# A change to a kernel

A Trainium2 kernel in raw Bass. Each change is traced through the code before it is run; then its result is given, and at the end why.

## The inputs

From the reference program:

~~~python
D_MODEL = 1024
BATCH = 1
SEQ = 256
DEPTH = 2
DEC_BATCH = 1
DEC_SEQ = 512
PAST_LEN = 128
GRID_W = 64
HEAD_DIM = 64
AXIAL_DIM = HEAD_DIM // 2
GQA_HEADS = 8
GQA_KV_HEADS = 2
GQA_GROUP = GQA_HEADS // GQA_KV_HEADS
DIFF_HEADS = 4
DIFF_V_DIM = 2 * HEAD_DIM
GQA_Q = GQA_HEADS * HEAD_DIM
GQA_KV = GQA_KV_HEADS * HEAD_DIM
DIFF_QK = DIFF_HEADS * 2 * HEAD_DIM
DIFF_V = DIFF_HEADS * DIFF_V_DIM
MIX_WIDTH = GQA_Q + DIFF_V
IN_WIDTH = GQA_Q + 2 * GQA_KV + 2 * DIFF_QK + DIFF_V
SPLITS = (GQA_Q, GQA_Q + GQA_KV, GQA_Q + 2 * GQA_KV, GQA_Q + 2 * GQA_KV + DIFF_QK, GQA_Q + 2 * GQA_KV + 2 * DIFF_QK)
D_FF = ((8 * D_MODEL + 3 * 256 - 1) // (3 * 256)) * 256
ROPE_THETA = 10000.0
Q_BLOCK = 128
NORM_EPS = 1e-6
DIFF_NORM_EPS = 1e-5
kernel_name = "hybrid_gqa_axial_diffattn_encoder"
_drawn_inputs = setup_inputs
def setup_inputs(seed: int = 0) -> dict:
    key = jax.random.key(seed)
    ks = jax.random.split(key, 18)
    f32 = jnp.float32
    def gain(k, shape):
        return 1.0 + 0.02 * jax.random.normal(k, shape, f32)
    return {
        "x_prompt": jax.random.normal(ks[0], (BATCH, SEQ, D_MODEL), f32),
        "x_sample": jax.random.normal(ks[1], (DEC_BATCH, DEC_SEQ, D_MODEL), f32),
        "w_in": jax.random.normal(ks[2], (DEPTH, D_MODEL, IN_WIDTH), f32) * D_MODEL ** -0.5,
        "w_out": jax.random.normal(ks[3], (DEPTH, MIX_WIDTH, D_MODEL), f32) * MIX_WIDTH ** -0.5,
        "attn_norm": gain(ks[4], (DEPTH, D_MODEL)),
        "gqa_q_norm": gain(ks[5], (DEPTH, HEAD_DIM)),
        "gqa_k_norm": gain(ks[6], (DEPTH, HEAD_DIM)),
        "diff_lambda_q1": 0.1 * jax.random.normal(ks[7], (DEPTH, HEAD_DIM), f32),
        "diff_lambda_k1": 0.1 * jax.random.normal(ks[8], (DEPTH, HEAD_DIM), f32),
        "diff_lambda_q2": 0.1 * jax.random.normal(ks[9], (DEPTH, HEAD_DIM), f32),
        "diff_lambda_k2": 0.1 * jax.random.normal(ks[10], (DEPTH, HEAD_DIM), f32),
        "diff_sub_norm": gain(ks[11], (DEPTH, DIFF_V_DIM)),
        "ffn_norm": gain(ks[12], (DEPTH, D_MODEL)),
        "w_gate_up": jax.random.normal(ks[13], (DEPTH, D_MODEL, 2 * D_FF), f32) * D_MODEL ** -0.5,
        "w_down": jax.random.normal(ks[14], (DEPTH, D_FF, D_MODEL), f32) * D_FF ** -0.5,
        "final_norm": gain(ks[15], (D_MODEL,)),
    }
def setup_inputs(seed=0):
    import zlib
    import numpy as np
    out = dict(_drawn_inputs(seed))
    spreads = {}
    factors = {'gqa_q_norm': 8.0,
     'gqa_k_norm': 8.0,
     'diff_lambda_q2': 4.136,
     'diff_sub_norm': 3.656,
     'ffn_norm': 3.2,
     'final_norm': 2.842}
    for name, (base, spread) in spreads.items():
        noise = np.random.default_rng([zlib.crc32(name.encode()), seed]).standard_normal(out[name].shape)
        drawn = base * np.exp(spread * noise) if base else spread * noise
        out[name] = __import__('jax').numpy.asarray(drawn.astype(out[name].dtype))
    for name, factor in factors.items():
        out[name] = (out[name] * factor).astype(out[name].dtype)
    return out
~~~

## The kernel

This version passes the check below. Parts that the changes do not touch are left out, as marked.

~~~python
import concourse.bass as bass
from concourse import mybir
from contextlib import ExitStack
F32 = mybir.dt.float32
F32R = mybir.dt.float32r
BF16 = mybir.dt.bfloat16
F16 = mybir.dt.float16
ALU = mybir.AluOpType
ACT = mybir.ActivationFunctionType
AX = mybir.AxisListType
P = 128
D = 1024
KT = D // P
T_PROMPT, T_SAMPLE = 2, 4
T = T_PROMPT + T_SAMPLE
TOK = T * P
HALF_TOK = TOK // 2
# ... lines 18 to 32 left out
SPLIT_CHUNKS = CHUNKS_IN + 6
# ... lines 34 to 43 left out
GROUPS = [2, 4, 4, 4, 4, 4]
FIRST = [sum(GROUPS[:_g]) for _g in range(len(GROUPS))]
LAST_G = len(GROUPS) - 1
assert sum(GROUPS) == FT
GROUP = 4
SEVEN = [_g for _g in range(LAST_G) if GROUPS[_g] == 4]
PLAIN = [_j for _g in range(len(GROUPS)) if _g not in SEVEN for _j in range(FIRST[_g], FIRST[_g] + GROUPS[_g])]
# ... lines 51 to 53 left out
T1, T2, T3, T4 = range(4)
# ... lines 55 to 59 left out
def group_before(j):
    return FIRST.index(j) - 1 if j and j in FIRST else None
def width(g):
    return 14 if g in SEVEN else 2 * GROUPS[g]
# ... lines 64 to 88 left out
def slots(j):
    if j % 2 == 0:
        return 2, 3
    return (1, 0) if group_before(j - 1) in SEVEN else (0, 1)
# ... lines 93 to 111 left out
for _j in range(FT):
# ... lines 113 to 115 left out
    if _g in SEVEN:
# ... lines 117 to 132 left out
for _g in SEVEN:
    for _i, (_b, _t) in enumerate([(B11, None), (B11, T1), (B11, T2), (B22, None), (B12, T3), (B21, None), (B21, T4)]):
        for _k in range(2):
            _r = seven_operand(_g, _i, _k)
            SOURCE[_r] = (DOWN_BUFFER[_b], ("down", _g, _b), _k * COLS, None)
            if _t is not None:
                DOWN_MADE[_r] = 4 * SEVEN.index(_g) + _t
for _g, _n in enumerate(GROUPS):
    for _c in range(2):
        for _k in range(0 if _g in SEVEN else _n):
# ... lines 143 to 146 left out
for _r in range(down_operand(LAST_G, 0, 0)):
    _last = any(_r == down_operand(_g, _c, _n - 1) for _g, _n in enumerate(GROUPS) if _g not in SEVEN for _c in range(2))
    _seven = any(_r == seven_operand(_g, _i, 1) for _g in SEVEN for _i in range(7))
    USED_AT.append((USED_AT[-1] if USED_AT else 0) + (T if _last else 3 if _seven else 0 if _r == OUT_R - 1 else 1))
ADDED_AT = [4 * T + sum(21 if _h in SEVEN else 2 * T for _h in range(_g)) for _g in range(len(GROUPS) + 1)]
FIRST_AT = {PRODUCT_1[_j] + (2 if group_before(_j - 1) in SEVEN else 0): _j for _j in range(2, FT)}
# ... lines 153 to 170 left out
def build(nc, x_prompt, x_sample, w_in, w_out, gqa_q_norm, gqa_k_norm, lam_vectors, sub_gains, gains, w_gate_up,
          w_down, ident_c, rope_c, laminit_c, y_prompt, y_sample):
    ctx = ExitStack()
    with ctx:
# ... lines 175 to 180 left out
            def at(self, l, k):
                return l * self.per + (self.credit + 1 + k)
# ... lines 183 to 240 left out
        with ExitStack() as ffn:
# ... lines 242 to 249 left out
            with ExitStack() as sevens:
                act_raw = sb("act_raw", [P, GROUP, TOK], F32, sevens)
                act_sum = sb("act_sum", [P, 2, HALF_TOK], F32, sevens)
# ... lines 253 to 277 left out
        def act_quarter(half, second):
            return act_raw[:, 2 * second:2 * second + 2, half * HALF_TOK:(half + 1) * HALF_TOK]
        def part_source(i):
            return [act_quarter(0, 0), act_sum[:, :, :], act_quarter(0, 0), act_sum[:, :, :], act_quarter(1, 0),
                    act_quarter(0, 1), act_quarter(1, 1)][i]
# ... lines 283 to 311 left out
        w_lo_done = Signal("w_lo_done", SPLIT_CHUNKS)
# ... lines 313 to 370 left out
        down_t = Signal("down_t", 4 * len(SEVEN))
        first_sum = Signal("first_sum", len(SEVEN))
        later_sums = Signal("later_sums", 3 * len(SEVEN))
        part_hi_done = Signal("part_hi_done", 7 * len(SEVEN))
        part_lo_done = Signal("part_lo_done", 7 * len(SEVEN))
# ... lines 376 to 410 left out
        def loaded(l, s, what):
            return (l * len(LOADS[s]) + (LOADS[s].index(what) + 1)) * 16
        def down_added(g, c, t):
            return ADDED_AT[g] + c * T + down_order(c).index(t)
# ... lines 415 to 418 left out
        def tile_left(l, j):
            if j in PLAIN:
                return actT_lo_done.sem, actT_lo_done.at(l, PLAIN.index(j))
# ... lines 422 to 428 left out
        def at(i, n=1):
            return bass.ds(i, n)
# ... lines 431 to 442 left out
        def _(sp):
            load_x(sp, 0)
            sp.dma_start(ident[:, :], ident_c).then_inc(ident_loaded.sem, 16)
            def load(l, n, src, k, cols):
# ... lines 447 to 450 left out
                elif n >= RAW:
                    sp.wait_ge(w_lo_done.sem, w_lo_done.at(l, n - RAW))
                sp.dma_start(w_raw[n % RAW][:, :].rearrange("p (k c) -> p k c", k=k),
                             src.rearrange("l p k c -> (l p) k c")).then_inc(w_loaded[n % RAW].sem, 16)
            def load_tile(l, j):
                for u in range(2):
# ... lines 457 to 459 left out
                    elif j == 1:
                        sp.wait_ge(w_lo_done.sem, w_lo_done.at(l, SPLIT_CHUNKS - RAW + u))
                    elif group_before(j - 1) in SEVEN:
                        g = group_before(j - 1)
                        if u:
                            sp.wait_ge(down_t.sem, down_t.at(l, 4 * SEVEN.index(g) + T4))
# ... lines 466 to 489 left out
            def load_seven(l, g):
                f0 = FIRST[g]
                for b, kk, c in ((B22, 2, 1), (B11, 0, 0), (B12, 0, 1), (B21, 2, 0)):
                    s = DOWN_BUFFER[b]
                    if b == B22 and g == SEVEN[0]:
# ... lines 495 to 501 left out
                    else:
                        sp.wait_ge(ff_lo.sem, ff_lo.at(l, seven_operand(g, 3, 1)))
                        sp.wait_ge(down_t.sem, down_t.at(l, 4 * SEVEN.index(g) + T3))
# ... lines 505 to 507 left out
            for l in range(L):
# ... lines 509 to 512 left out
                        n += 1
                        if l == 0 and n <= RAW:
                            for t in ((3,), (4, 5))[n - 1]:
                                load_x(sp, t)
                for kk, c in ((0, 0), (2, 0), (0, 1), (2, 1), (4, 0), (6, 0), (4, 1), (6, 1)):
                    load(l, n, wout[at(l), :, kk:kk + 2, c * COLS:(c + 1) * COLS], 2, COLS)
                    n += 1
                for j in range(FT):
                    load_tile(l, j)
                    if group_before(j) in SEVEN:
                        load_seven(l, group_before(j))
                    elif group_before(j) is not None:
                        load_down(l, group_before(j))
                load_down(l, LAST_G)
            for t in range(T):
                dst = y_prompt[0, t * P:(t + 1) * P, :] if t < T_PROMPT else \
                    y_sample[0, (t - T_PROMPT) * P:(t - T_PROMPT + 1) * P, :]
                sp.wait_ge(h_ready.sem, h_ready.at(L, t))
                sp.dma_start(dst, h_row[:, t % 3, :]).then_inc(y_stored[t % 3].sem, 16)
            for s in range(3):
# ... lines 533 to 542 stand in the diff
                pool.dma_start(sub_all[:, :], sub_gains).then_inc(const_loaded.sem, 16)
                pool.dma_start(rope[:, :, :, :], rope_c).then_inc(const_loaded.sem, 16)
            pool.memset(neg_half[:, :], -0.5).then_inc(pool_consts.sem, 1)
            pool.memset(eps_col[:, :], EPS).then_inc(pool_consts.sem, 1)
            def inverse_rms(l, e, sums, sums_ready, mean, mean_ready, out, out_ready, eps):
                pool.wait_ge(sums_ready.sem, sums_ready.at(l, e))
                pool.tensor_tensor(mean, sums, eps, ALU.add).then_inc(mean_ready.sem, 1)
                pool.wait_ge(mean_ready.sem, mean_ready.at(l, e))
                pool.tensor_tensor(out, mean, neg_half[:, 0:out.shape[1]], ALU.pow).then_inc(out_ready.sem, 1)
            def row_rms(l, m, t):
                e = T + POS[t] if m else t
                c = slice(t, t + 1)
                inverse_rms(l, e, ss[:, c], ss_done, ms[:, c], ms_done, rstd[:, c], rstd_done, eps_col[:, 0:1])
# ... lines 556 to 563 stand in the diff
                pool.tensor_tensor(r2[:, 0:COLS], r2[:, COLS:D], r1[:, 0:COLS], ALU.subtract).then_inc(s34_done.sem, 1)
            def fourth_row(l, p):
                r1 = h_rows[:, p, :]
                pool.wait_ge(block_tr.sem, block_tr.at(l, EVENT[A12, p]))
                pool.tensor_tensor(r1[:, COLS:D], r1[:, COLS:D], r1[:, 0:COLS],
                                   ALU.subtract).then_inc(s34_done.sem, 1)
            def first_combinations(l, j):
                gs, us = slots(j)
                gate, up = raw_of(gs), raw_of(us)
                pool.wait_ge(ff_loaded[us].sem, loaded(l, us, ("up", j)))
                pool.wait_ge(ff_lo.sem, ff_lo.at(l, operand(j, 1)))
                pool.tensor_tensor(gate[:, 0:COLS], up[:, 0:COLS], gate[:, 0:COLS],
                                   ALU.subtract).then_inc(t_done.sem, 1)
                pool.wait_ge(t_done.sem, t_done.at(l, combination(j, 0)))
                pool.tensor_tensor(up[:, 0:COLS], up[:, COLS:2 * COLS], up[:, 0:COLS],
                                   ALU.subtract).then_inc(t_done.sem, 1)
            def second_combinations(l, j):
                gs, us = slots(j)
                gate, up = raw_of(gs), raw_of(us)
                pool.wait_ge(ff_lo.sem, ff_lo.at(l, operand(j, 5)))
                pool.tensor_tensor(gate[:, 0:COLS], up[:, COLS:2 * COLS], gate[:, 0:COLS],
                                   ALU.subtract).then_inc(t_done.sem, 1)
                pool.wait_ge(t_done.sem, t_done.at(l, combination(j, 2)))
# ... lines 587 to 606 stand in the diff
                pool.wait_ge(qk_hi_done.sem, qk_hi_done.at(l, p * 4 + (2 * part + i)))
                pool.tensor_tensor(lo[:, cols], one(qkT[:, at(b), cols]), hi[:, cols].bitcast(F32),
                                   ALU.subtract).then_inc(qk_split.sem, 1)
            def split_both(l, p, part, i, b):
                cols = PARTS[part]
                hi = (q_hi, k_hi)[i]
                pool.wait_ge(scores_done.sem, scores_done.at(l, ((p - 1) * T + (5 if part else 1)) * 2 + 1))
                pool.tensor_copy(hi[:, cols], one(qkT[:, at(b), cols])).then_inc(qk_hi_done.sem, 1)
                split_low(l, p, part, i, b)
            def chunk_low(l, n):
                pool.wait_ge(w_hi_done.sem, w_hi_done.at(l, n))
                pool.tensor_tensor(w_lo[n % SPLIT][:, :], w_raw[n % RAW][:, :], w_hi[n % SPLIT][:, :].bitcast(F32),
                                   ALU.subtract).then_inc(w_lo_done.sem, 1)
            def split_chunk(l, n):
                pool.wait_ge(w_loaded[n % RAW].sem, (l * (CHUNKS // RAW) + n // RAW + 1) * 16)
                pool.wait_ge(USED[n - SPLIT][0].sem, USED[n - SPLIT][0].at(l, USED[n - SPLIT][1]))
                pool.tensor_copy(w_hi[n % SPLIT][:, :], w_raw[n % RAW][:, :]).then_inc(w_hi_done.sem, 1)
                chunk_low(l, n)
            def head_rms(l, p, t):
                c = slice(t, t + 1)
                inverse_rms(l, (p - 4) * T + t, oss[:, c], oss_done, oms[:, c], oms_done, orstd[:, c], orstd_done,
                            eps_row[:, c])
                pool.wait_ge(orstd_done.sem, orstd_done.at(l, (p - 4) * T + t))
                pool.wait_ge(o_taken.sem, o_taken.at(l, (p - 4) * T + t))
                pool.tensor_scalar(mix[:, t, :], mix[:, t, :], orstd[:, c], None, ALU.mult).then_inc(mix_diff.sem, 1)
# ... lines 632 to 637 stand in the diff
                for g in range(2):
                    heads = PROJ[g][3]
                    for t in range(T):
                        e = g * T + t
                        b = t % 2
                        if e >= 2:
                            pool.wait_ge(scaled.sem, scaled.at(l, e - 2))
                        inverse_rms(l, e, hss[:, b, 0:heads], hss_done, hms[:, b, 0:heads], hms_done,
                                    hrstd[:, b, 0:heads], hrstd_done, eps_col[:, 0:heads])
                for part in range(2):
                    split_low(l, 0, part, 0, 0)
                    split_low(l, 0, part, 1, 8)
                for p in range(4):
                    for part in range(2):
                        split_both(l, p + 1, part, 0, p + 1)
                        split_both(l, p + 1, part, 1, 8 + (p + 1) // 2 if p < 3 else 10)
                    if p < 2:
                        split_chunk(l, CHUNKS_IN + p)
                for p in range(4, PAIRS):
                    for t in range(T):
                        head_rms(l, p, t)
                        if p == 5 and t in (3, 4):
                            chunk_low(l, CHUNKS_IN + t - 1)
                        if t in (0, 2) and p < PAIRS - 1:
                            split_low(l, p + 1, t // 2, 0, p + 1)
                            split_low(l, p + 1, t // 2, 1, p + 7)
                row_rms(l, 1, 0)
                row_rms(l, 1, 1)
                row_rms(l, 1, 3)
                third_row(l, 0)
                row_rms(l, 1, 4)
                fourth_row(l, 0)
                third_row(l, 1)
                row_rms(l, 1, 2)
                fourth_row(l, 1)
                first_combinations(l, 0)
                row_rms(l, 1, 5)
                first_combinations(l, 1)
# ... lines 676 to 685 stand in the diff
            norm(L, 0)
        @block.scalar
        def _(act):
            def high(l, n0, turn, used, event):
                act.wait_ge(w_loaded[n0 % RAW].sem, (l * (CHUNKS // RAW) + (turn + 1)) * 16)
                if used is not None:
                    act.wait_ge(used.sem, used.at(l, event))
                act.activation(w_hi[n0 % SPLIT][:, :], w_raw[n0 % RAW][:, :], ACT.Copy).then_inc(w_hi_done.sem, 1)
            def high_at(l, n):
                if n < SPLIT:
                    used, event = (last_used, n - len(LAST_USED)) if l else (None, 0)
                else:
                    used, event = USED[n - SPLIT]
                high(l, n, (n if n < CHUNKS_IN + 4 else n + 2) // RAW, used, event)
            def output_high(l, r):
                n = CHUNKS_IN + 4 + r // 2
                act.wait_ge(w_loaded[n % RAW].sem, (l * (CHUNKS // RAW) + n // RAW + 1) * 16)
                act.activation(ring_of(r)[0], w_raw[n % RAW][:, r % 2 * COLS:(r % 2 + 1) * COLS],
                               ACT.Copy).then_inc(ff_hi.sem, 1)
            def operand_high(l, r):
                s, what, off, made = SOURCE[r]
                act.wait_ge(ff_loaded[s].sem, loaded(l, s, what))
                if made is not None:
                    act.wait_ge(t_done.sem, t_done.at(l, made))
                if r in DOWN_MADE:
                    act.wait_ge(down_t.sem, down_t.at(l, DOWN_MADE[r]))
                if r < RING - 1:
                    act.wait_ge(late_used.sem, late_used.at(l, r - OUT_R))
                elif r == RING - 1:
                    act.wait_ge(out_done.sem, out_done.at(l, 2 * T - 2))
                elif r - RING == OUT_R - 1:
                    act.wait_ge(out_done.sem, out_done.at(l, 2 * T - 1))
                else:
                    act.wait_ge(ff_used.sem, ff_used.at(l, USED_AT[r - RING] - 1))
                act.activation(ring_of(r)[0], raw_of(s)[:, off:off + COLS], ACT.Copy).then_inc(ff_hi.sem, 1)
# ... lines 721 to 828 left out
            def part_high(l, g, i):
                e = SEVEN.index(g)
                if i >= 2:
                    act.wait_ge(ff_used.sem, seven_used(l, g, i - 2))
                elif e:
                    act.wait_ge(ff_used.sem, seven_used(l, g - 1, 6 - i))
                if i == 0:
                    act.wait_ge(act_ready.sem, act_ready.at(l, FIRST[g] + 1))
                elif i == 1:
                    act.wait_ge(first_sum.sem, first_sum.at(l, e))
                elif i in (2, 3, 4):
                    act.wait_ge(later_sums.sem, later_sums.at(l, 3 * e + (1, 2, 0)[i - 2]))
                act.activation(part_hi[:, i % 2, :, :], part_source(i), ACT.Copy).then_inc(part_hi_done.sem, 1)
# ... lines 842 to 937 left out
            for l in range(L):
# ... lines 939 to 979 left out
                operand_high(l, OUT_R + 13)
                operand_high(l, OUT_R + 14)
                silu_second(l, 0)
                operand_high(l, OUT_R + 15)
                act_high(l, 0)
                for j in range(2, FT - 1):
                    s = stage_start(j)
                    if j > 2:
                        keep_u2(l, j - 1)
                    operand_high(l, s + 5)
                    keep_p1(l, j)
                    operand_high(l, s + 6)
                    keep_u3(l, j - 1)
                    operand_high(l, s + 7)
                    g = group_before(j)
                    if g in SEVEN:
                        operand_high(l, s + 8)
                        part_high(l, g, 0)
                        silu_first(l, j)
# ... lines 999 to 1007 stand in the diff
                            part_high(l, g, i + 1)
                            operand_high(l, s + (14 + 2 * i))
                        operand_high(l, s + 25)
                        continue
                    silu_first(l, j)
                    operand_high(l, s + 8)
                    operand_high(l, s + 9)
                    silu_second(l, j - 1)
                    operand_high(l, s + 10)
                    operand_high(l, s + 11)
                    if j - 1 in PLAIN:
                        act_high(l, j - 1)
                    if group_before(j) is not None:
                        for i in range(2 * GROUPS[group_before(j)]):
                            operand_high(l, s + (12 + i))
                s = stage_start(FT - 1)
                keep_u2(l, FT - 2)
                operand_high(l, s + 5)
                keep_p1(l, FT - 1)
                operand_high(l, s + 6)
                keep_u3(l, FT - 2)
                operand_high(l, s + 7)
                operand_high(l, s + 8)
# ... lines 1031 to 1056 left out
        def _(dve):
            def low(l, n0, n):
                dve.wait_ge(w_hi_done.sem, w_hi_done.at(l, n))
                dve.tensor_tensor(w_lo[n0 % SPLIT][:, :], w_raw[n0 % RAW][:, :], w_hi[n0 % SPLIT][:, :].bitcast(F32),
                                  ALU.subtract).then_inc(w_lo_done.sem, 1)
            def normed_row(l, m, t, free, free_value):
                dve.wait_ge(rstd_done.sem, rstd_done.at(l, T + POS[t] if m else t))
                if free is not None:
                    dve.wait_ge(free.sem, free_value)
                dst = h_rows[:, t, :] if m else h_row[:, t % 3, :]
                dve.scalar_tensor_tensor(dst, x[:, t, :], rstd[:, t:t + 1], gain[:, :], ALU.mult,
                                         ALU.mult).then_inc(h_ready.sem, 1)
            def late_row(l, t):
                if l < L:
                    normed_row(l, 0, t, h_tr, h_tr.at(l, 2 * (t - 3) + 1))
                else:
                    normed_row(l, 0, t, y_stored[t % 3], 16)
            def first_combinations(l, j):
# ... lines 1075 to 1078 left out
                dve.tensor_tensor(gate[:, 0:COLS], up[:, 0:COLS], gate[:, 0:COLS],
                                   ALU.subtract).then_inc(t_done.sem, 1)
                dve.wait_ge(t_done.sem, t_done.at(l, combination(j, 0)))
                dve.tensor_tensor(up[:, 0:COLS], up[:, COLS:2 * COLS], up[:, 0:COLS],
                                   ALU.subtract).then_inc(t_done.sem, 1)
            def second_combinations(l, j):
# ... lines 1085 to 1089 left out
                dve.tensor_tensor(gate[:, 0:COLS], up[:, COLS:2 * COLS], gate[:, 0:COLS],
                                   ALU.subtract).then_inc(t_done.sem, 1)
                dve.wait_ge(t_done.sem, t_done.at(l, combination(j, 2)))
                dve.wait_ge(ff_lo.sem, ff_lo.at(l, operand(j, 2)))
                dve.tensor_tensor(gate[:, COLS:2 * COLS], gate[:, COLS:2 * COLS], gate[:, 0:COLS],
                                   ALU.subtract).then_inc(t_done.sem, 1)
            def operand_low(l, r):
                s, off = (r // 2 % RAW, r % 2 * COLS) if r < OUT_R else (SOURCE[r][0], SOURCE[r][2])
                hi, lo = ring_of(r)
                dve.wait_ge(ff_hi.sem, ff_hi.at(l, r))
                dve.tensor_tensor(lo, raw_of(s)[:, off:off + COLS], hi.bitcast(F32),
                                  ALU.subtract).then_inc(ff_lo.sem, 1)
                if r in FIRST_AT:
                    first_combinations(l, FIRST_AT[r])
                elif r in PRODUCT_5[1:]:
                    second_combinations(l, PRODUCT_5.index(r))
            def block_low(l, e):
# ... lines 1107 to 1109 left out
                dve.tensor_tensor(lo, bank[:, BLOCK_BANK[e], :].rearrange("p (k q) -> p k q", q=P), hi.bitcast(F32),
                                  ALU.subtract).then_inc(block_lo.sem, 1)
            def early_rows(l, p):
# ... lines 1113 to 1117 left out
                dve.tensor_tensor(r1[:, 0:COLS], s1_row(p), r1[:, 0:COLS], ALU.subtract).then_inc(s12_done.sem, 1)
# ... lines 1119 to 1139 left out
            def act_low(l, j):
                k = j % GROUP
                dve.wait_ge(actT_hi_done.sem, actT_hi_done.at(l, PLAIN.index(j)))
                dve.tensor_tensor(actT_lo[:, k, :], gate_pair(j), actT_hi[:, k, :].bitcast(F32),
                                  ALU.subtract).then_inc(actT_lo_done.sem, 1)
            def transposed_low(l, t):
                for b in range(2):
                    e = 2 * t + b
                    dve.wait_ge(hT_hi_done.sem, hT_hi_done.at(l, e))
                    dst = (slice(None), slice(4 * b, 4 * b + 4), slice(t * P, (t + 1) * P))
                    dve.tensor_tensor(hT_lo[dst], bank[:, BANK_T + b, :].rearrange("p (k q) -> p k q", q=P),
                                      hT_hi[dst].bitcast(F32), ALU.subtract).then_inc(hT_lo_done.sem, 1)
            def add_down(l, g, c, t):
                o = down_order(c).index(t)
                dve.wait_ge(ff_used.sem, ff_used.at(l, USED_AT[down_operand(g, c, GROUPS[g] - 1)] - T + o))
                xs = x[:, t, c * COLS:(c + 1) * COLS]
                dve.tensor_tensor(xs, xs, bank[:, DOWN_BANK[t], :], ALU.add).then_inc(x_added.sem, 1)
            def down_combination(l, g, t):
                e = 4 * SEVEN.index(g)
                if t == T1:
                    dve.wait_ge(ff_loaded[1].sem, loaded(l, 1, ("down", g, B12)))
                    dve.wait_ge(ff_lo.sem, ff_lo.at(l, seven_operand(g, 0, 1)))
                    out, a, b = 0, 1, 0
                elif t == T3:
                    dve.wait_ge(down_t.sem, down_t.at(l, e + T1))
                    out, a, b = 1, 4, 1
                elif t == T2:
                    dve.wait_ge(ff_loaded[4].sem, loaded(l, 4, ("down", g, B22)))
                    dve.wait_ge(ff_lo.sem, ff_lo.at(l, seven_operand(g, 1, 1)))
                    out, a, b = 0, 4, 0
                else:
                    dve.wait_ge(ff_lo.sem, ff_lo.at(l, seven_operand(g, 5, 1)))
                    out, a, b = 4, 4, 0
                dve.tensor_tensor(raw_of(out)[:, :], raw_of(a)[:, :], raw_of(b)[:, :],
                                   ALU.subtract).then_inc(down_t.sem, 1)
            def sum_first(l, g):
# ... lines 1176 to 1181 stand in the diff
                dve.tensor_tensor(part_lo[:, i % 2, :, :], part_source(i), hi, ALU.subtract).then_inc(part_lo_done.sem, 1)
            def add_seven(l, g, i, m):
                half, c = QUARTER[i]
                dve.wait_ge(ff_used.sem, ff_used.at(l, USED_AT[seven_operand(g, i, 1)] - 3 + m))
                if i == 3:
                    dve.wait_ge(x_added.sem, x_added.at(l, seven_added(g, 2, m)))
                xs = x[:, 3 * half + m, c * COLS:(c + 1) * COLS]
                dve.tensor_tensor(xs, xs, bank[:, (DOWN_W if i % 2 else DOWN_X)[m], :], ALU.add).then_inc(x_added.sem, 1)
            def add_last(l, u):
                dve.wait_ge(last_done.sem, last_done.at(l, u))
                c = last_halves(u // 2)[u % 2]
                xs = x[:, u // 2, c * COLS:(c + 1) * COLS]
                dve.tensor_tensor(xs, xs, bank[:, LAST_BANK[u % T], :], ALU.add).then_inc(x_added.sem, 1)
            def value_place(g, t):
                if g == G_KV:
                    return slice(0, P), bank[:, t, P:2 * P], v_rest_kv[t % 2]
                return slice(P, P + DIFF_V), bank[:, t, :], v_rest_dv[t % 2]
            def value_rest(l, g, t):
                e = t if g == G_KV else T + t
# ... lines 1201 to 1204 left out
                dve.tensor_tensor(rest, src, v[0][:, t, cols], ALU.subtract).then_inc(v_rest.sem, 1)
            def third_part(l, g, t):
# ... lines 1207 to 1209 left out
                dve.tensor_tensor(v[2][:, t, cols], rest, v[1][:, t, cols], ALU.subtract).then_inc(v2_done.sem, 1)
# ... lines 1211 to 1292 left out
            def probT_low(l, e, t, h, b, scale):
                nk = seq_of(t)[1] // P
                dve.wait_ge(pT_hi[h].sem, pT_hi[h].at(l, e))
                dve.scalar_tensor_tensor(probT[:, b, 1, 0:nk, :],
                                         bank[:, BANK_PT + b, 0:nk * P].rearrange("p (k q) -> p k q", q=P), scale,
                                         probT[:, b, 0, 0:nk, :], ALU.mult, ALU.subtract).then_inc(pT_lo[h].sem, 1)
            def mixT_low(l, p, part, gqa, e=0):
# ... lines 1300 to 1303 left out
                if gqa:
                    i = dve.tensor_tensor(dst, bank[:, mix_bank(e), 0:n * P], hi, ALU.subtract)
                else:
                    i = dve.scalar_tensor_tensor(dst, bank[:, mix_bank(e), 0:n * P], sub_gain[:, :], hi, ALU.mult,
                                                 ALU.subtract)
# ... lines 1309 to 1372 left out
            def lambdas():
                dve.wait_ge(lam_loaded.sem, 16)
                dve.wait_ge(laminit_loaded.sem, 16)
                pairs = lam_in[:, :, :, :].rearrange("p (s a) l d -> p s a (l d)", a=2)
                dve.tensor_tensor(lam_prod[:, :, :, :].rearrange("p s l d -> p s (l d)"), pairs[:, :, 0, :],
                                  pairs[:, :, 1, :], ALU.mult).then_inc(lam_step.sem, 1)
                dve.wait_ge(lam_step.sem, 1)
                dve.tensor_reduce(lam_sum[:, :, :], lam_prod[:, :, :, :], AX.X, ALU.add).then_inc(lam_step.sem, 1)
                dve.wait_ge(lam_exp_done.sem, 1)
                dve.tensor_tensor(lam_dif[:, :], lam_exp[:, 1, :], lam_exp[:, 0, :], ALU.subtract).then_inc(lam_step.sem, 1)
                dve.wait_ge(lam_step.sem, 3)
                dve.tensor_tensor(lam_dif[:, :], lam_dif[:, :], laminit[:, 0, :], ALU.subtract).then_inc(lam_step.sem, 1)
                dve.wait_ge(lam_step.sem, 4)
                dve.tensor_scalar(lam_s[:, 0, :], lam_dif[:, :], -1.0, 1.0, ALU.mult, ALU.max).then_inc(lam_step.sem, 1)
                dve.wait_ge(lam_step.sem, 5)
                dve.tensor_tensor(lam_s[:, 0, :], lam_s[:, 0, :], lam_dif[:, :], ALU.max).then_inc(lam_step.sem, 1)
                dve.wait_ge(lam_step.sem, 6)
                dve.reciprocal(lam_s[:, 1, :], lam_s[:, 0, :]).then_inc(lam_step.sem, 1)
                dve.wait_ge(lam_step.sem, 7)
            dve.sem_inc(mix_gqa.sem, 2)
# ... lines 1393 to 1411 stand in the diff
                for g, (_, _, k, _) in enumerate(PROJ):
                    for c in range(KT // k):
                        if g == G_KV and c == 0:
                            low(l, 2, 2)
                            n += 1
                            continue
                        if g and c < 3:
                            rotate(l, g - 1, 2 * c)
                            rotate(l, g - 1, 2 * c + 1)
                        if c == KT // k - 1:
                            read_projection(l, g)
                        if n + 2 < CHUNKS_IN:
                            low(l, n + 2, n + 2)
                        if g == G_KV:
                            layer_constants(l)
                        n += 1
                row_max(l, 1, 1)
                for e in range(GROUPED):
                    grouped_step(l, e)
                probT_low(l, GROUPED - 1, T - 1, 1, 1, P_SCALE)
# ... lines 1432 to 1435 left out
                low(l, SPLIT_CHUNKS - 2, SPLIT_CHUNKS - 2)
                low(l, SPLIT_CHUNKS - 1, SPLIT_CHUNKS - 1)
# ... lines 1438 to 1443 left out
                normed_row(l, 1, 0, None, None)
                add_to_x(l, 4)
                normed_row(l, 1, 1, None, None)
# ... lines 1447 to 1452 left out
                normed_row(l, 1, 3, None, None)
# ... lines 1454 to 1458 left out
                normed_row(l, 1, 4, None, None)
# ... lines 1460 to 1468 left out
                normed_row(l, 1, 2, None, None)
# ... lines 1470 to 1477 left out
                normed_row(l, 1, 5, None, None)
# ... lines 1479 to 1498 left out
                up_first(l, 0)
                gated(l, 0)
                act_low(l, 0)
                for j in range(2, FT - 1):
                    s = stage_start(j)
                    operand_low(l, s + 4)
                    operand_low(l, s + 5)
                    up_second(l, j - 1)
                    operand_low(l, s + 6)
                    g = group_before(j)
                    if g in SEVEN:
                        operand_low(l, s + 7)
                        operand_low(l, s + 8)
                        down_combination(l, g, T1)
                        gate_first(l, j)
                        part_low(l, g, 0)
                        operand_low(l, s + 9)
                        operand_low(l, s + 10)
                        down_combination(l, g, T2)
# ... lines 1518 to 1531 stand in the diff
                            operand_low(l, s + (14 + 2 * i))
                            if i == 2:
                                down_combination(l, g, T4)
                        for i in (5, 6):
                            for m in range(3):
                                add_seven(l, g, i, m)
                        continue
                    gate_first(l, j)
                    operand_low(l, s + 7)
                    operand_low(l, s + 8)
                    operand_low(l, s + 9)
                    up_first(l, j - 1)
                    gated(l, j - 1)
                    operand_low(l, s + 10)
                    if j - 1 in PLAIN:
                        act_low(l, j - 1)
                    if g is not None:
                        n = GROUPS[g]
                        for i in range(2 * n):
# ... lines 1551 to 1579 left out
                for t in range(T):
                    add_last(l, 2 * t)
                    if t == T - 1 and l + 1 < L:
                        low(l + 1, 0, 0)
                    add_last(l, 2 * t + 1)
                    if t == T - 1 and l + 1 < L:
                        low(l + 1, 1, 1)
                    if t and l + 1 < L:
                        transposed_low(l + 1, t - 1)
                    if t < 3:
                        normed_row(l + 1, 0, t, None, None)
                    else:
                        late_row(l + 1, t)
# ... lines 1593 to 1595 left out
        def _(pe):
# ... lines 1597 to 1714 left out
            def fill(l, m):
                f, half = divmod(m, 2)
                n = CHUNKS_IN + f // T * 2 + half
                if f % T == 0:
                    pe.wait_ge(w_lo_done.sem, w_lo_done.at(l, n))
# ... lines 1720 to 1752 left out
            for l in range(L):
# ... lines 1754 to 1761 left out
                if l == 0:
                    transpose_rows(l, 0)
                    for t in range(T + 2):
                        if t < T:
                            if t + 1 < T:
                                transpose_rows(l, t + 1)
                            if t == 0:
                                pe.wait_ge(w_lo_done.sem, w_lo_done.at(l, 0))
                            pe.wait_ge(hT_lo_done.sem, hT_lo_done.at(l, 2 * t + 1))
                            proj_product(G_KV, t, 0, 0)
                        if t == 2:
                            pe.wait_ge(w_lo_done.sem, w_lo_done.at(l, 1))
                        if t >= 2:
                            proj_product(G_KV, t - 2, 1, 1)
                else:
                    for t in range(T):
                        if t == 0:
                            pe.wait_ge(w_lo_done.sem, w_lo_done.at(l, 0))
# ... lines 1780 to 1782 left out
                        pe.wait_ge(x_added.sem, x_added.at(l - 1, last_added(T + LAST_BANK.index(t))))
                        proj_product(G_KV, t, 0, 0)
                    pe.wait_ge(w_lo_done.sem, w_lo_done.at(l, 1))
# ... lines 1786 to 1788 left out
                for g in range(1, len(PROJ)):
                    for c in range(4):
                        pe.wait_ge(w_lo_done.sem, w_lo_done.at(l, n))
# ... lines 1792 to 1821 left out
                def output_unit(u):
# ... lines 1823 to 1826 left out
                    for k in range(4, KT):
# ... lines 1828 to 1831 left out
                        else:
                            n = SPLIT_CHUNKS - 2 + (k - 4) // 2
                            b_hi, b_lo = [ap[:, k % 2, :] for ap in chunk(n, 2)]
                            if u == 2:
                                pe.wait_ge(w_lo_done.sem, w_lo_done.at(l, n))
# ... lines 1837 to 1890 left out
                def after_down(j, t):
                    g = group_before(j - (2 if t == 2 else 1))
                    if g in SEVEN:
# ... lines 1894 to 1945 left out
                def down(g):
                    n = GROUPS[g]
                    j = FIRST[g] + n - 1
                    for c in range(2):
                        for k in range(n):
# ... lines 1951 to 1954 left out
                            if c == 0:
                                pe.wait_ge(actT_lo_done.sem, actT_lo_done.at(l, PLAIN.index(FIRST[g] + k)))
# ... lines 1957 to 1971 left out
                def down_seven(g):
                    j = FIRST[g] + 3
                    for i in range(7):
                        pe.wait_ge(part_lo_done.sem, part_lo_done.at(l, 7 * SEVEN.index(g) + i))
                        for k in range(2):
# ... lines 1977 to 1979 left out
                            for m in range(3):
                                b = (DOWN_W if i % 2 else DOWN_X)[m]
                                if k == 0:
                                    if i >= 2:
                                        pe.wait_ge(x_added.sem, x_added.at(l, seven_added(g, i - 2, m)))
                                    elif b in (6, 7):
                                        pe.wait_ge(x_added.sem, x_added.at(
                                            l, down_added(0, 1, m) if g == SEVEN[0] else seven_added(g - 1, 6, m)))
# ... lines 1988 to 2018 left out
                def last_down(t):
# ... lines 2020 to 2022 left out
                    for i, (c, k) in enumerate(order):
# ... lines 2024 to 2028 left out
                        if first:
                            out[c] = last_unit(2 * t + last_halves(t).index(c))
                        if t == 0:
                            pe.wait_ge(ff_lo.sem, ff_lo.at(l, r))
                            pe.wait_ge(actT_lo_done.sem, actT_lo_done.at(l, PLAIN.index(FIRST[LAST_G] + k)))
# ... lines 2034 to 2055 left out
                for j in range(2, FT - 1):
# ... lines 2057 to 2063 left out
                    if group_before(j) in SEVEN:
# ... lines 2065 to 2122 left out
~~~

## The check

Each version is built for the chip and then run in the instruction-level simulator with its race detector on. The run must end, and the outputs must be finite and agree with the reference within bounds. A version can fail by a data race, a semaphore race, a deadlock, NaN or inf, wrong values, a read of memory that it has not written, or a refusal by the build. The simulator fills memory that was never written with NaN and refuses most reads of bytes that still belong to an earlier tile.

## Change 1, to the kernel above

~~~diff
--- before.py
+++ after.py
@@ -533,10 +533,11 @@
                 sp.wait_ge(y_stored[s].sem, 16 * T // 3)
         @block.gpsimd
         def _(pool):
-            def later_loads():
+            def lambda_loads():
                 pool.dma_start(lam_in[:, :, :, :].rearrange("p i l d -> p (i l d)"),
                                row(lam_vectors.rearrange("i l d -> (i l d)"))).then_inc(lam_loaded.sem, 16)
                 pool.dma_start(laminit[:, :, :], laminit_c).then_inc(laminit_loaded.sem, 16)
+            def later_loads():
                 for i, src in enumerate((gqa_q_norm, gqa_k_norm)):
                     pool.dma_start(qk_gain[:, i, :, :].rearrange("p l d -> p (l d)"),
                                    row(src.rearrange("l d -> (l d)"))).then_inc(const_loaded.sem, 16)
@@ -556,8 +557,10 @@
             def norm(l, m):
                 for t in range(T):
                     row_rms(l, m, t)
-                    if l == 0 and t == 2:
-                        later_loads()
+                    if l == 0 and t == 3:
+                        lambda_loads()
+                        pool.wait_ge(w_lo_done.sem, w_lo_done.at(l, 0))
+                        chunk_low(l, 1)
             def third_row(l, p):
                 r1, r2 = h_rows[:, p, :], h_rows[:, p + 3, :]
                 pool.wait_ge(s12_done.sem, s12_done.at(l, 2 * p + 1))
@@ -587,20 +590,6 @@
                 pool.wait_ge(ff_lo.sem, ff_lo.at(l, operand(j, 2)))
                 pool.tensor_tensor(gate[:, COLS:2 * COLS], gate[:, COLS:2 * COLS], gate[:, 0:COLS],
                                    ALU.subtract).then_inc(t_done.sem, 1)
-            def later_sum(l, g, n):
-                e = SEVEN.index(g)
-                if n == 0:
-                    pool.wait_ge(first_sum.sem, first_sum.at(l, e))
-                    out, a, b = act_quarter(1, 0), act_quarter(0, 0), act_quarter(1, 0)
-                elif n == 1:
-                    pool.wait_ge(part_lo_done.sem, part_lo_done.at(l, 7 * e))
-                    pool.wait_ge(later_sums.sem, later_sums.at(l, 3 * e))
-                    out, a, b = act_quarter(0, 0), act_sum[:, :, :], act_quarter(0, 0)
-                else:
-                    pool.wait_ge(part_lo_done.sem, part_lo_done.at(l, 7 * e + 1))
-                    pool.wait_ge(later_sums.sem, later_sums.at(l, 3 * e + 1))
-                    out, a, b = act_sum[:, :, :], act_quarter(0, 1), act_quarter(0, 0)
-                pool.tensor_tensor(out, a, b, ALU.subtract).then_inc(later_sums.sem, 1)
             def split_low(l, p, part, i, b):
                 cols = PARTS[part]
                 hi, lo = ((q_hi, q_lo), (k_hi, k_lo))[i]
@@ -632,6 +621,8 @@
             pool.wait_ge(pool_consts.sem, 2)
             for l in range(L):
                 norm(l, 0)
+                if l == 0:
+                    later_loads()
                 pool.wait_ge(h_ready.sem, h_ready.at(l, T - 1))
                 pool.dma_start(gain[:, :],
                                row(gains[at(l * 2 + 1), :].rearrange("o c -> (o c)"))).then_inc(gain_loaded.sem, 16)
@@ -676,10 +667,6 @@
                 second_combinations(l, 0)
                 third_row(l, 2)
                 fourth_row(l, 2)
-                for g in SEVEN:
-                    later_sum(l, g, 0)
-                    later_sum(l, g, 1)
-                    later_sum(l, g, 2)
                 pool.wait_ge(ff_lo.sem, ff_lo.at(l, seven_operand(SEVEN[-1], 6, 1)))
                 pool.dma_start(gain[:, :],
                                row(gains[at(l * 2 + 2), :].rearrange("o c -> (o c)"))).then_inc(gain_loaded.sem, 16)
@@ -999,9 +986,8 @@
                         operand_high(l, s + 9)
                         operand_high(l, s + 10)
                         silu_second(l, j - 1)
-                        operand_high(l, s + 11)
                         part_high(l, g, 1)
-                        for i in range(12, 15):
+                        for i in range(11, 15):
                             operand_high(l, s + i)
                         for i in range(1, 6):
                             operand_high(l, s + (13 + 2 * i))
@@ -1176,6 +1162,20 @@
                 dve.wait_ge(act_ready.sem, act_ready.at(l, FIRST[g] + 3))
                 dve.tensor_tensor(act_sum[:, :, :], act_quarter(1, 0), act_quarter(1, 1),
                                   ALU.add).then_inc(first_sum.sem, 1)
+            def later_sum(l, g, n):
+                e = SEVEN.index(g)
+                if n == 0:
+                    dve.wait_ge(first_sum.sem, first_sum.at(l, e))
+                    out, a, b = act_quarter(1, 0), act_quarter(0, 0), act_quarter(1, 0)
+                elif n == 1:
+                    dve.wait_ge(part_lo_done.sem, part_lo_done.at(l, 7 * e))
+                    dve.wait_ge(later_sums.sem, later_sums.at(l, 3 * e))
+                    out, a, b = act_quarter(0, 0), act_sum[:, :, :], act_quarter(0, 0)
+                else:
+                    dve.wait_ge(part_lo_done.sem, part_lo_done.at(l, 7 * e + 1))
+                    dve.wait_ge(later_sums.sem, later_sums.at(l, 3 * e + 1))
+                    out, a, b = act_sum[:, :, :], act_quarter(0, 1), act_quarter(0, 0)
+                dve.tensor_tensor(out, a, b, ALU.subtract).then_inc(later_sums.sem, 1)
             def part_low(l, g, i):
                 hi = part_hi[:, i % 2, :, :].bitcast(F32)
                 dve.wait_ge(part_hi_done.sem, part_hi_done.at(l, 7 * SEVEN.index(g) + i))
@@ -1393,19 +1393,17 @@
             dve.sem_inc(o_taken.sem, 1)
             dve.sem_inc(mixT_lo_done.sem, 1)
             dve.wait_ge(first_gain_loaded.sem, 16)
-            for t in range(3):
+            for t in range(2):
                 normed_row(0, 0, t, None, None)
             for l in range(L):
                 if l == 0:
                     transposed_low(l, 0)
                     low(l, 0, 0)
-                    late_row(l, 3)
-                    transposed_low(l, 1)
-                    late_row(l, 4)
-                    low(l, 1, 1)
-                    transposed_low(l, 2)
-                    late_row(l, 5)
-                    for t in range(3, T):
+                    normed_row(l, 0, 2, None, None)
+                    for t in range(1, 4):
+                        transposed_low(l, t)
+                        late_row(l, t + 2)
+                    for t in range(4, T):
                         transposed_low(l, t)
                     lambdas()
                 n = 0
@@ -1518,14 +1516,17 @@
                         up_first(l, j - 1)
                         gated(l, j - 1)
                         sum_first(l, g)
-                        operand_low(l, s + 11)
+                        later_sum(l, g, 0)
                         part_low(l, g, 1)
-                        down_combination(l, g, T3)
-                        for i in range(12, 15):
+                        later_sum(l, g, 1)
+                        later_sum(l, g, 2)
+                        for i in range(11, 15):
                             operand_low(l, s + i)
                         for i in range(1, 6):
                             add_seven(l, g, i - 1, 0)
                             part_low(l, g, i + 1)
+                            if i == 1:
+                                down_combination(l, g, T3)
                             add_seven(l, g, i - 1, 1)
                             operand_low(l, s + (13 + 2 * i))
                             add_seven(l, g, i - 1, 2)
~~~

### Trace

1. Hunks in order.
 - Pool: `lambda_loads` split from `later_loads` (`lam_loaded`, `laminit_loaded`, `const_loaded`).
 - Pool `norm`: at l=0, t=3 it issues `lambda_loads()`, waits for `w_lo_done.at(0, 0)` and runs `chunk_low(0, 1)` (`w_lo[1 % SPLIT]`, `w_lo_done`).
 - Pool: `later_sum` removed; `later_loads()` called after `norm(0, 0)`; the loop over SEVEN removed.
 - Scalar: `part_high(l, g, 1)` moved ahead of `operand_high(s + 11)`.
 - Vector: `later_sum` added (`act_raw`, `act_sum`, `later_sums`).
 - Vector prelude: rows reordered, `low(0, 1, 1)` removed.
 - Vector stage: three `later_sum` calls around `part_low(1)`; T3 moved into i == 1; operand 11 moved after the sums.

2. Chunk 1 residual in layer 0. Values: `at(0, k)` is k + 1 plus the credit, here counted as k + 1. Vector `low(0, 0, 0)` raises `w_lo_done` to 1. Pool waits for 1, then `chunk_low(0, 1)` waits for `w_hi_done.at(0, 1)`, writes `w_lo[1 % SPLIT]` and raises it to 2. Operands are SBUF with plain subtraction, as `split_chunk` already has. The order of increments 0 and 1 is therefore fixed by the Pool wait.

3. Can Vector `low(0, 2, 2)` increment before Pool's chunk 1, so that a wait for 2 is met by the wrong one? It follows `transposed_low(5)` on the Vector queue. PE's loop at t = 2 runs `transpose_rows(3)`, then waits for `w_lo_done.at(0, 1)`, and only at t = 3 runs `transpose_rows(4)`. `transposed_low(4)` needs the Scalar copy of those transposes. Thus every later Vector increment follows PE's wait for 2, which at that time only chunks 0 and 1 can meet. The suspected semaphore race closes on that PE wait. Layer 1 keeps `low(l + 1, 1, 1)` on Vector.

4. SP uses the same semaphore: load n waits for `w_lo_done.at(l, n - RAW)`. `((3,), (4, 5))[n - 1]` under `n <= RAW` makes RAW 2, so chunks 0 and 1 and rows 3 to 5 of x load without this wait. Load 2 needs 1, load 3 needs 2. Load 3 overwrites `w_raw[1]` only after Pool's read of it finished.

5. Can Pool stall in `norm` and close a cycle, since rows 4 and 5 of `rstd` now follow chunk 1? Vector order: rows 0, 1; `transposed_low(0)`; `low(0)`; row 2; then t=1: `transposed_low(1)`, row 3; t=2: `transposed_low(2)`, row 4; t=3: `transposed_low(3)`, row 5; then `transposed_low(4)` and `(5)`. `low(0)` needs rows 0 and 1 at most for PE's two first transposes, both with `rstd` done. So Pool's first wait is met.

6. The second wait is `w_hi_done.at(0, 1)` from Scalar, whose prelude is left out. In the passing code PE could not transpose row 4 before chunk 1's residual, so Scalar's high copy of chunk 1 cannot sit behind row 4's transposed copies. At the most it sits behind row 3's. Those need row 3 normalised, and perhaps a transpose bank freed by `transposed_low(2)`. Row 3 follows `transposed_low(1)`, its `rstd` is made before Pool stalls, and `transposed_low(2)` now stands before row 4. Nothing on that path needs `rstd` 4. The cycle does not form.

7. Row buffers: rows 0, 1, 2 use slots 0, 1, 2 for the first time. `late_row` for 3, 4, 5 waits for `h_tr.at` of 1, 3, 5, thus for both transposes of rows 0, 1, 2. `h_ready` increments stay in row order. `transposed_low(3)` before row 5 needs only row 3's transposes, issued by PE before the wait for chunk 1. Closed.

8. Constant loads. `lambda_loads()` is issued before Pool's waits, and `lambdas()` waits 16 on each of its two semaphores. `later_loads()` has the same DMAs and total on `const_loaded`, and is issued before Pool waits for `h_ready` of row 5. Its consumers' waits are largely left out, but the printed projection and rotation work comes after the prelude. No printed line needs it earlier.

9. `later_sum` on Vector, e = 0, layer 0.
 - n=0 waits for `first_sum`, so `sum_first` has finished reading quarter (1,0) and writing `act_sum`. It writes (1,0) = (0,0) − (1,0), giving `later_sums` 1.
 - `part_low(1)` reads `act_sum` after `part_hi_done` 2.
 - n=1 waits for `part_lo_done` 1 and `later_sums` 1: part 0's reads of (0,0) are over. It writes (0,0) = sum − (0,0).
 - n=2 waits for `part_lo_done` 2 and `later_sums` 2: part 1's and n=1's reads of `act_sum` are over. It writes `act_sum` = (0,1) − (0,0).

 The Trainium skill says of VectorE that a same-engine read after write needs a semaphore; each pair above has one. For e = 3 the targets become 10, 11, 12 and the part targets 22 and 23, still issued beforehand by the same queue.

10. Readers: `part_high` 2, 3, 4 wait for `later_sums` 2, 3, 1. Matching `part_low` calls wait for the high copy, which carries that order. Increments now all come from Vector instead of all from Pool. Rewriting of `act_raw` by the next group comes after `part_low(6)` and the sums in Vector order; some of its explicit waits are left out but unchanged.

11. Does moving `part_high(1)` deadlock? It waits for `first_sum`, made after `gated(j - 1)`; `silu_second(j - 1)` precedes it on Scalar. Even before, Vector's operand 11 followed `sum_first`, so `gated` never depended on operand 11. Vector's `part_low(1)` now precedes operand 11 in the same order as Scalar.

12. T3's place. Ring positions: Vector starts stages at s' + 4 and a seven stage ends after s + 24, so s' = s + 21, that is 7 + 14 operands. T1, T2 and T4 wait for operands (0,1), (1,1), (5,1) after positions 8, 10, 18. Consecutive placement from s + 7 fits exactly: (4,0) is s + 15. T3 in i == 1 stands before `operand_low(s + 15)`; operands 11 to 14 are parts 2 and 3, needing T2 and B22. Scalar's `operand_high(s + 15)` waits for T3 after `part_high(2)`, while Vector's `part_low(2)` before T3 needs only that `part_high(2)`. No cycle.

13. T3's memory: it reads buffers 4 and 1 and writes 1. B21's reload waits for both `ff_lo` of (3,1) and T3, so buffer 4 is intact. `down_t` increments remain T1, T2, T3, T4. B21 arrives later, before operand 5 at s + 17, and SP's wait for T3 blocks no load that operands 11 to 14 need. T4 remains at i == 2.

14. Removed Pool waits: Pool's next act is the wait for `ff_lo` of the last seven group's operand (6,1), then the `gain` DMA. That wait lies after every Vector use of `gain` in the second norm. No ordering is lost.

15. Forecast: the riskiest access is Pool's increment of `w_lo_done` beside Vector's, ordered by Pool's wait for chunk 0 and PE's wait for chunk 1 before transposing row 4. The unseen Scalar prelude and `const_loaded` waits leave a small residue. A pass is expected.

Verdict before the run: it passes the check (chance of passing: 85 in 100).

### Result

The version deadlocked.

~~~text
DeadlockException: Deadlock detected!
simulate(): machine quiescent with 17 timeline(s) still parked — deadlock:
  core 0 I-14270: parked on SemWait { wait: SyncWait { sync_type: semaphore, id: 185, ant_name: Some("part_lo_done"), wait_mode: sem_ge_imm, wait_value: Some(3), wait_reg: None }, receive_overhead_ns: 12 }
  core 0 I-147: parked on SemWait { wait: SyncWait { sync_type: semaphore, id: 181, ant_name: Some("down_t"), wait_mode: sem_ge_imm, wait_value: Some(3), wait_reg: None }, receive_overhead_ns: 0 }
  core 0 I-2440: parked on SemWait { wait: SyncWait { sync_type: semaphore, id: 181, ant_name: Some("down_t"), wait_mode: sem_ge_imm, wait_value: Some(3), wait_reg: None }, receive_overhead_ns: 4 }
  core 0 I-6639: parked on SemWait { wait: SyncWait { sync_type: semaphore, id: 184, ant_name: Some("part_hi_done"), wait_mode: sem_ge_imm, wait_value: Some(3), wait_reg: None }, receive_overhead_ns: 7 }
[cut]
~~~

## Trying a fix

In layer 0 the first seven group has `down_t` counts 1 to 4 for T1 to T4. The waits for `down_t` 3 are for T3: likely SP's B21 load and Scalar's `operand_high(l, s + 15)`, operand (4, 0), through `DOWN_MADE`. `part_hi_done` 3 is Vector's `part_low(l, g, 2)`; `part_lo_done` 3 is PE's part 2. The rest of the message is cut. Step 12 of the trace has Scalar's order reversed. At i == 1 the printed loop runs `operand_high(l, s + (13 + 2 * i))` first and `part_high(l, g, i + 1)` next. The change put T3 behind `part_low(l, g, 2)`, so Scalar waits for T3 and Vector for `part_high` 2. With Scalar's order as printed, T3 must precede that `part_low`. Before the loop it also needs no PE product. T1, T2 and T4 already precede their operands' blocking work.

~~~diff
--- before.py
+++ after.py
@@ -1523,9 +1523,8 @@
                         for i in range(11, 15):
                             operand_low(l, s + i)
+                        down_combination(l, g, T3)
                         for i in range(1, 6):
                             add_seven(l, g, i - 1, 0)
                             part_low(l, g, i + 1)
-                            if i == 1:
-                                down_combination(l, g, T3)
                             add_seven(l, g, i - 1, 1)
                             operand_low(l, s + (13 + 2 * i))
~~~

T3 then needs only T1 and the B22 load that T2 already waited for, so Scalar passes operand (4, 0) and reaches `part_high` 2. Each `down_t` count keeps its place, and buffer 4 is still reloaded only after T3. No wait or tile is added. What remains is a fault in later groups, layer 1 or the left-out lines that the deadlock hid, such as a consumer of `const_loaded`; the printed orders of `later_sum` and the chunk 1 residual hold. Chance of passing: 88 in 100.

The patched version passed the check.

The pass confirms that T3's place was the fault, and no second one showed; the patched version was not run on a chip. The patch cures the cycle. It gives up T3 behind the first `add_seven` and `part_low(l, g, 2)`. T3 directly before that `part_low` would also break the cycle (not run). "it also needs no PE product" is too strong: `operand_high` 11 to 14, ahead of T3, likely wait for `ff_used` slots.

## Why change 1 failed

The rule comes from the code: two in-order queues deadlock when each waits for an increment that stands behind the other's wait. Before change 1, T3 stood ahead of the loop and so ahead of `part_low(l, g, 2)`, which protected the same Scalar order. A chip should hang too (not run): the Trainium skill's page on debugging hangs lists unsatisfiable semaphore waits as a usual cause.

The trace in hindsight. Step 12 went wrong. It says "Scalar's `operand_high(s + 15)` waits for T3 after `part_high(2)`" and concludes "No cycle." The diff's last Scalar context lines print `operand_high(l, s + (13 + 2 * i))` directly inside `for i in range(1, 6):`, and the kernel prints `part_high(l, g, i + 1)` below it. With i = 1 the order is s + 15, `part_high(2)`, s + 16.

The step already had the other facts: s + 15 is operand (4, 0), it needs T3, and Vector's `part_low(2)` before T3 needs `part_high(2)`. Writing the two queues side by side would have shown the cycle. Step 11 checked the moved `part_high(1)` but not the moved T3, and step 15 ranked the `w_lo_done` order as the main risk. The operand positions of step 12 and the memory argument of step 13 hold, and the patched version keeps both.

To carry over. When a producer is moved later on one engine's queue, past a wait on a second engine, read the second engine's printed order for that same trip. Check that the increment it must give does not stand behind its own wait for the moved producer.
